# A change to a kernel

A Trainium2 kernel in raw Bass. Each change is traced through the code before it is run; then its result is given, and at the end why.

## The inputs

From the reference program:

~~~python
D_MODEL = 1024
BATCH = 1
SEQ = 256
DEPTH = 1
GRID_W = 64
WIN_H = 8
WIN_W = 16
NA_HEADS = 8
NA_HEAD_DIM = 64
NA_WIDTH = NA_HEADS * NA_HEAD_DIM
SG_GROUPS = 4
SG_GROUP_DIM = 128
SG_WIDTH = SG_GROUPS * SG_GROUP_DIM
SG_CHUNK = 128
IN_COLS = 3 * NA_WIDTH + 2 * SG_WIDTH + 2 * D_MODEL
PEER_HEADS = 8
PEER_N_KEYS = 128
PEER_N_EXPERTS = PEER_N_KEYS * PEER_N_KEYS
PEER_KEY_DIM = 256
PEER_HALF = PEER_KEY_DIM // 2
PEER_TOPK = 16
PEER_BLOCK = 128
DN_ALPHA = (2 * DEPTH) ** 0.25
DN_BETA = (8 * DEPTH) ** -0.25
LN_EPS = 1e-5
kernel_name = "hybrid_natten_sgu_peer_deepnorm"
_drawn_inputs = setup_inputs
def setup_inputs(seed: int = 0) -> dict:
    key = jax.random.key(seed)
    ks = jax.random.split(key, 20)
    f32 = jnp.float32
    nrm = lambda k, shp, sc: jax.random.normal(k, shp, f32) * sc
    L = DEPTH
    return {
        "x": nrm(ks[0], (BATCH, SEQ, D_MODEL), 1.0),
        "w_in": nrm(ks[1], (L, D_MODEL, IN_COLS), D_MODEL ** -0.5),
        "na_rpb": nrm(ks[2], (L, NA_HEADS, 2 * WIN_H - 1, 2 * WIN_W - 1), 0.1),
        "sg_norm_g": 1.0 + nrm(ks[3], (L, SG_WIDTH), 0.02),
        "sg_norm_b": nrm(ks[4], (L, SG_WIDTH), 0.02),
        "sg_spatial_w": nrm(ks[5], (L, SG_GROUPS, SG_CHUNK, SG_CHUNK), SG_CHUNK ** -0.5),
        "sg_spatial_b": 1.0 + nrm(ks[6], (L, SG_GROUPS, SG_CHUNK), 0.02),
        "w_branch_na": nrm(ks[7], (L, NA_WIDTH, D_MODEL), NA_WIDTH ** -0.5),
        "w_branch_sg": nrm(ks[8], (L, SG_WIDTH, D_MODEL), SG_WIDTH ** -0.5),
        "w_out": nrm(ks[9], (L, D_MODEL, D_MODEL), DN_BETA * D_MODEL ** -0.5),
        "ln1_g": 1.0 + nrm(ks[10], (L, D_MODEL), 0.02),
        "ln1_b": nrm(ks[11], (L, D_MODEL), 0.02),
        "peer_wq": nrm(ks[12], (L, D_MODEL, PEER_HEADS * PEER_KEY_DIM), D_MODEL ** -0.5),
        "peer_subkeys1": nrm(ks[13], (L, PEER_N_KEYS, PEER_HALF), PEER_HALF ** -0.5),
        "peer_subkeys2": nrm(ks[14], (L, PEER_N_KEYS, PEER_HALF), PEER_HALF ** -0.5),
        "peer_u": nrm(ks[15], (L, PEER_N_EXPERTS, D_MODEL), D_MODEL ** -0.5),
        "peer_v": nrm(ks[16], (L, PEER_N_EXPERTS, D_MODEL), DN_BETA),
        "ln2_g": 1.0 + nrm(ks[17], (L, D_MODEL), 0.02),
        "ln2_b": nrm(ks[18], (L, D_MODEL), 0.02),
    }
def setup_inputs(seed=0):
    import zlib
    import numpy as np
    out = dict(_drawn_inputs(seed))
    spreads = {}
    factors = {'na_rpb': 2.869,
     'sg_norm_g': 3.716,
     'sg_norm_b': 3.712,
     'sg_spatial_b': 3.512,
     'ln2_g': 2.87,
     'ln2_b': 2.903}
    for name, (base, spread) in spreads.items():
        noise = np.random.default_rng([zlib.crc32(name.encode()), seed]).standard_normal(out[name].shape)
        drawn = base * np.exp(spread * noise) if base else spread * noise
        out[name] = __import__('jax').numpy.asarray(drawn.astype(out[name].dtype))
    for name, factor in factors.items():
        out[name] = (out[name] * factor).astype(out[name].dtype)
    return out
~~~

## The kernel

This version passes the check below. Parts that the changes do not touch are left out, as marked.

~~~python
import math
import concourse.bass as bass
from concourse import mybir
F32 = mybir.dt.float32
F32R = mybir.dt.float32r
U32 = mybir.dt.uint32
ALU = mybir.AluOpType
ACT = mybir.ActivationFunctionType
AX_X = mybir.AxisListType.X
P = 128
D = 1024
T = 256
TB = T // P
KD = D // P
# ... lines 15 to 20 left out
KW = W5 // P
GROUPS = 4
PH = 8
NK = 128
TOPK = 16
SLOTS = PH * TOPK
ALPHA = 2.0 ** 0.25
EPS = 1e-5
LOWEST = -3.0e38
MASKED = -1.0e30
NB = NK
NPRE = 48
GROUP = 4
ROUNDS = (NB - NPRE) // GROUP
BODY = 4
AHEAD = 2
FILLS = 24
# ... lines 38 to 44 stand in the diff
COL0 = {"q": 0, "k": W5, "v": 2 * W5, "su": 3 * W5, "sv": 4 * W5,
        "ga0": 5 * W5, "ga1": 6 * W5, "gb0": 7 * W5, "gb1": 8 * W5}
NHC = 2 * len(CHUNKS)
JOBS = []
for _c, _n in enumerate(CHUNKS):
    if _n in ("na", "sg"):
        JOBS += [(_n + "0", [2 * _c]), (_n + "1", [2 * _c + 1])]
    else:
        JOBS.append((_n, [2 * _c, 2 * _c + 1]))
JOB = {n: j for j, (n, _) in enumerate(JOBS)}
JOB_OF_HC = {h: j for j, (_, hs) in enumerate(JOBS) for h in hs}
LAST_HC = {j: hs[-1] for j, (_, hs) in enumerate(JOBS)}
HC = {n: 2 * c for c, n in enumerate(CHUNKS)}
BIAS_HEADS = ((0, 2), (2, 5), (5, HEADS))
BIAS_RUN = (ROWS - 1) * RPB_W + GRID_W
ATT0 = HC["v"] + 2
MIX0 = HC["sv"] + 5
YSGT0 = MIX0 + 3
OUT_PARTS = [(0, 0, D), (1, 0, D // 2), (1, D // 2, D // 2)]
PICKS_AT = {HC["w1"]: [0, 1], HC["w1"] + 1: [2], HC["w2"] + 1: [3, 4], HC["w3"]: [5]}
ROUTE_AT = {HC["w2"]: 0, HC["w3"] + 1: 1}
# ... lines 66 to 82 left out
def splits_by(cost):
    return int((NPRE - 2) * cost / ALL_COST + 1e-6)
EXP_AFTER = [min(NPRE, 3 + splits_by(batch_costs(n) + pick_costs(6 * BATCHES[n][3]) - pick_costs(6 * BATCHES[n - 1][3])))
# ... lines 86 to 88 left out
def free(ap, *dims, start=0):
    return bass.AP(ap.tensor, ap.offset + start, [list(ap.ap[0]), *[list(d) for d in dims]])
def hybrid_block(nc, x, w_in, na_rpb, sg_norm_g, sg_norm_b, sg_spatial_w, sg_spatial_b, w_branch_na,
# ... lines 92 to 148 left out
    u_raw = sb("u_raw", [P, 4, D], 153 * K1)
    uT_hi = sb("uT_hi", [P, 4, KD, P], 169 * K1, F32R)
    uT_lo = sb("uT_lo", [P, 4, KD, P], 185 * K1, F32R)
    uT_raw = sb("uT_raw", [P, 4, KD, P], 185 * K1)
# ... lines 153 to 176 left out
    shift = small[:, 86:87]
    ln1gT = small[:, 88:96]
    ln1bT = small[:, 96:104]
    ps = nc.psum_tensor("ps", [P, 8, 512], F32).__enter__()
    weights = nc.dram_tensor("expert_weights", (NB * P, T), F32)
    table = weights.ap()
    table_cells = table.rearrange("e t -> (e t)").unsqueeze(1)
    def block_of(n):
        return NB - NPRE // 2 + n if n < NPRE // 2 else n - NPRE // 2
    def acc(j):
        return ps[:, 2 * (j % 2):2 * (j % 2) + 2, :].rearrange("p a b -> p (a b)")
    names = ["x_in0", "x_in1", "rpb_in0", "rpb_in1", "rpb_in2", "ws_in", "bs_in", "sgn_in", "ln1_in", "sk_in", "ln2_in",
             "w_first", "w_second", "w_hi_first", "w_lo_first", "w_in0", "w_in1", "w_hi_done", "w_lo_done", "w_used", "o1_first", "residual", "acc_free0", "acc_free1",
             "pool_done", "mask_done", "ident_ready", "tp_done", "tp_copied", "score_done", "logit_done",
             "max_done", "exp_done", "prob_ready", "probT_done", "probT_copied", "pv_done", "yna_hi_done",
             "yna_lo_done", "mix_done", "sgln_done", "ysg_done", "ysgT_done", "ysgT_hi_done",
             "ysgT_lo_done", "merged_sum", "mrg_hi_done", "mrg_lo_done", "ln_var", "ln_std", "shift_ready", "first_normed", "second_normed", "x1T_done", "scaled", "x1_ready", "ln1T_in",
# ... lines 194 to 200 stand in the diff
    class Chain:
        def __init__(self, eng, sem):
            self.eng, self.sem, self.n = eng, sem, 0
        def step(self, ins):
            ins.then_inc(self.sem, 1)
            self.n += 1
            return self.n
        def wait(self, n=None):
            self.eng.wait_ge(self.sem, self.n if n is None else n)
    u_dram = peer_u[0]
    v_dram = peer_v[0]
    def chunk_source(n):
        if n in COL0:
            return w_in[0, :, COL0[n]:COL0[n] + W5].rearrange("(p k) n -> p k n", p=P)
        if n in ("na", "sg"):
            w = w_branch_na if n == "na" else w_branch_sg
            return w[0].rearrange("(k p) n -> p k n", p=P)
        c = int(n[1]) * W5
        if n[0] == "w":
            return peer_wq[0, :, c:c + W5].rearrange("(p k) n -> p k n", p=P)
        return w_out[0, :, c:c + W5].rearrange("(k p) n -> p k n", p=P)
    def half_source(hc):
        c = hc // 2
        raw = w_raw[:, c % 2, :]
        if CHUNKS[c] in ("na", "sg"):
            return raw.rearrange("p (k n) -> p k n", k=KW)[:, :, (hc % 2) * W5:(hc % 2 + 1) * W5]
        return raw.rearrange("p (k n) -> p k n", k=KD)[:, (hc % 2) * KW:(hc % 2 + 1) * KW, :]
    blocks = nc.Block()
    block = blocks.__enter__()
    @block.sync
    def _(sp):
        def zero_part(n):
            rows = NB * P // ZERO_DMAS
            if n == 0:
                sp.wait_ge(s["zero_set"], 2)
# ... lines 236 to 241 stand in the diff
            dst = w_raw[:, c % 2, :].rearrange("p (k n) -> p k n", k=KW if n in ("na", "sg") else KD)
            if c == 0:
                sp.dma_start(dst[:, 0:KW // 2, :], chunk_source(n)[:, 0:KW // 2, :]).then_inc(s["w_first"], 16)
                for t in range(TB):
                    sp.dma_start(xres[:, t, :], x[0, t * P:(t + 1) * P, :]).then_inc(s[f"x_in{t}"], 16)
                sp.dma_start(dst[:, KW // 2:KW, :], chunk_source(n)[:, KW // 2:KW, :]).then_inc(s["w_second"], 16)
                sp.dma_start(dst[:, KW:KD, :], chunk_source(n)[:, KW:KD, :]).then_inc(s["w_in0"], 16)
            else:
                sp.dma_start(dst, chunk_source(n)).then_inc(s[f"w_in{c % 2}"], 16)
            if c == 0:
                sp.dma_start(ws_raw[:], sg_spatial_w[0].rearrange("g p q -> p g q")).then_inc(s["ws_in"], 16)
                sp.dma_start(sk_raw[:, 0, :], peer_subkeys1[0]).then_inc(s["sk_in"], 16)
                sp.dma_start(sk_raw[:, 1, :], peer_subkeys2[0]).then_inc(s["sk_in"], 16)
            if c == 2:
                sp.dma_start(bsT, sg_spatial_b[0].rearrange("g p -> p g"),
# ... lines 257 to 271 stand in the diff
                sp.dma_start(u_raw[a * Q:(a + 1) * Q, slot, :].rearrange("p (c m) -> p c m", c=NQ), rows[a]) \
                    .then_inc(s[f"u_in{slot}"], 16)
        def load_v(b, slot):
            sp.dma_start(v_raw[:, slot, :], v_dram[bass.ds(b * P, P), :]).then_inc(s[f"v_in{slot}"], 16)
        def load_g_second(b, slot):
            sp.dma_start(g_in[:, slot, P:T], table[bass.ds(b * P, P), P:T]).then_inc(s[f"g_in{slot}"], 16)
        def load_fill(f):
            b, place = f + FILL_BLOCK, f % GROUP
            sp.dma_start(g_fill[:, place, :], table[b * P:(b + 1) * P, 0:P]).then_inc(s[f"g_fill_in{place}"], 16)
# ... lines 281 to 290 stand in the diff
        load_u(block_of(NPRE), 0)
        sp.wait_ge(s["u_read"], NPRE)
        for k in range(1, GROUP):
            load_u_squares(block_of(NPRE + k), k)
        with sp.Fori(0, ROUNDS - 1) as i:
            sp.wait_ge(s["u_read"], i + (NPRE + 1))
            load_u(GROUP * i + block_of(NPRE + GROUP), 0)
            for k in range(1, GROUP):
                sp.wait_ge(s["u_turned"], (GROUP - 1) * i + k)
                load_u_squares(GROUP * i + block_of(NPRE + GROUP + k), k)
        sp.wait_ge(s["scattered0"], 16 * SLOTS)
        sp.wait_ge(s["u_read"], NPRE + ROUNDS)
        load_fill(0)
        for k in range(1, GROUP):
            sp.wait_ge(s["u_turned"], (GROUP - 1) * (ROUNDS - 1) + k)
            load_fill(k)
        for f in range(GROUP, FILLS):
# ... lines 308 to 345 left out
    def _(pool):
# ... lines 347 to 360 left out
        def load_bias(group):
            h0, h1 = BIAS_HEADS[group]
            for r in range(ROWS):
                at = (h0 * RPB_H + WIN_H - ROWS + r) * RPB_W + WIN_W - GRID_W
                src = bass.AP(na_rpb.tensor, na_rpb.offset + at,
# ... lines 366 to 395 left out
        for t, h, k0, k1 in ORDER:
# ... lines 397 to 401 left out
            for k in range(h * TOPK + k0, h * TOPK + k1):
                pool.indirect_dma_start(
                    out=table_cells, out_offset=bass.IndirectOffsetOnAxis(ap=cell[:, t, k:k + 1], axis=0),
# ... lines 405 to 407 left out
    def _(act):
        def split_act(n, first_tp):
            for g in range(4):
                act.wait_ge(s["tp_done"], first_tp + g + 1)
                act.activation(act_hi[:, 2 * g:2 * g + 2, :].rearrange("p a b -> p (a b)"), ps[:, 4 + g, :],
                               ACT.Copy).then_inc(s["act_hi_done"], 1)
        def copy_constants():
            act.wait_ge(s["tp_done"], 5)
            act.activation(wsT[:].rearrange("p a b -> p (a b)"), ps[:, 4, :], ACT.Copy).then_inc(s["tp_copied"], 1)
            act.wait_ge(s["tp_done"], 6)
            act.activation(skT[:].rearrange("p a b -> p (a b)"), ps[:, 5, 0:2 * P], ACT.Copy) \
                .then_inc(s["tp_copied"], 1)
        def free_acc(ins, j):
            ins.then_inc(s[f"acc_free{j % 2}"], 1)
        def evacuate(j):
            name = JOBS[j][0]
            a = acc(j)
            act.wait_ge(s["w_used"], LAST_HC[j] + 1)
            if name in ("q", "k", "v"):
                dst = {"q": qT, "k": kT, "v": v_sb}[name]
                free_acc(act.activation(dst[:].rearrange("p a b -> p (a b)"), a, ACT.Copy), j)
            elif name[0] == "g":
                i = j - JOB["ga0"]
# ... lines 431 to 435 left out
            elif name in ("w0", "w1", "w2", "w3"):
# ... lines 437 to 440 left out
                free_acc(act.activation(pqT[:, i % 2, m0:KW].rearrange("p a b -> p (a b)"), a[:, m0 * T:KW * T],
                                        ACT.Copy), j)
# ... lines 443 to 448 left out
        def copy_probT(h):
# ... lines 450 to 452 left out
            act.activation(probT[:, h % 2].rearrange("p a b -> p (a b)"), ps[:, 5, :], ACT.Copy) \
                .then_inc(s["probT_copied"], 1)
        def yna_split(pair):
            act.wait_ge(s["pv_done"], 2 * pair + 2)
            act.activation(yna_hi[:, pair, :], ps[:, 6, 0:T], ACT.Copy).then_inc(s["yna_hi_done"], 1)
        def ysg_split(b):
            act.wait_ge(s["ysgT_done"], b + 1)
            act.activation(ysgT_hi[:, 2 * b:2 * b + 2, :].rearrange("p a b -> p (a b)"), ps[:, 7, :],
                           ACT.Copy).then_inc(s["ysgT_hi_done"], 1)
        def sqrt_var(n, cols):
            act.wait_ge(s["ln_var"], TB * (n + 1))
            act.activation(rstd[:, 0:cols], mv.rearrange("p (b s) -> p b s", s=2)[:, 0:cols, 1], ACT.Sqrt,
                           bias=eps).then_inc(s["ln_std"], 1)
        def first_query():
            act.wait_ge(s["pq_first"], 1)
            act.activation(pqT[:, 0, 0:2].rearrange("p a b -> p (a b)"), acc(JOB["w0"])[:, 0:2 * T], ACT.Copy) \
                .then_inc(s["pqT_first"], 1)
        def copy_scores(h0, h1):
            act.wait_ge(s["key_scores"], h1)
            act.activation(sc[:, h0:h1].rearrange("p a b c d -> p (a b c d)"),
                           ps[:, 4 + h0 % 2:5 + (h1 - 1) % 2, :].rearrange("p a b -> p (a b)"),
                           ACT.Copy).then_inc(s["sc_copied"], 1)
        def round_uT(read, banks, dst):
# ... lines 476 to 481 stand in the diff
            part = gw[:, t0:t1, h0 * TOPK:h1 * TOPK]
            act.activation(part, part, ACT.Exp).then_inc(s["soft_exp"], 1)
        for hc in range(NHC + 2):
            if hc < NHC:
                c = hc // 2
                if hc == 0:
                    act.wait_ge(s["w_first"], 16)
                    act.activation(w_hi[:, 0, 0:KW // 2], half_source(0)[:, 0:KW // 2], ACT.Copy) \
                        .then_inc(s["w_hi_first"], 1)
                    split_act(0, 0)
                    act.wait_ge(s["w_second"], 16)
                else:
                    act.wait_ge(s[f"w_in{c % 2}"], 16 * (c // 2 + 1))
                if hc >= 2:
                    act.wait_ge(s["w_used"], hc - 1)
                k0 = 0 if hc else KW // 2
                act.activation(w_hi[:, hc % 2, k0:KW], half_source(hc)[:, k0:KW], ACT.Copy).then_inc(s["w_hi_done"], 1)
            if hc == HC["w1"]:
# ... lines 500 to 509 left out
            if 0 <= h < HEADS:
                attention_exp(h)
            if 0 <= h - 2 < HEADS:
                copy_probT(h - 2)
            if h - 4 >= 1 and (h - 4) % 2 == 1 and h - 4 < HEADS:
                yna_split((h - 4) // 2)
            if hc == HC["sv"] + 2:
                sqrt_var(0, TB)
            for b in range(2):
                if hc == YSGT0 + 2 * b + 1:
                    ysg_split(b)
            if hc in (HC["na"] + 2, HC["na"] + 3):
                i = hc - HC["na"] - 2
                act.wait_ge(s["merged_sum"], i + 1)
                act.activation(mrg_hi[:, 4 * i:4 * i + 4, :].rearrange("p a b -> p (a b)"),
                               gates[:, 4 * i:4 * i + 4, :].rearrange("p a b -> p (a b)"), ACT.Copy,
                               scale=0.5).then_inc(s["mrg_hi_done"], 1)
# ... lines 527 to 534 stand in the diff
                    .then_inc(s["second_normed"], 1)
                act.wait_ge(s["ln1T_in"], 32)
                for k in range(KD):
                    act.wait_ge(s["tp_done"], 6 + k // 2 + 1)
                    act.activation(x1T[:, k, :], ps[:, 4 + k // 2, k % 2 * T:(k % 2 + 1) * T], ACT.Identity,
                                   bias=ln1bT[:, k:k + 1], scale=ln1gT[:, k:k + 1]).then_inc(s["x1T_done"], 1)
            if HC["w0"] + 3 <= hc and (hc - HC["w0"] - 3) % 2 == 0 and (hc - HC["w0"] - 3) // 2 < 4:
                i = (hc - HC["w0"] - 3) // 2
                copy_scores(2 * i + (i == 0), 2 * i + 2)
            if ROUTE_AT.get(hc) == 1:
                route_exp(1)
        def gelu(n, bank, b):
            act.wait_ge(s["a_done"], n + 1)
            act.activation(H[:, bass.ds(b * T, T)], ps[:, bank, 0:T], ACT.Gelu_apprx_tanh) \
                .then_inc(s["act_done"], 1)
        def round_turned(turned, slot):
            act.wait_ge(s["u_turned"], turned)
            act.activation(uT_hi[:, slot].rearrange("p a b -> p (a b)"),
# ... lines 553 to 559 stand in the diff
            else:
                round_turned(1, 1)
            gelu(n, n % 2, block_of(n))
        def main_step(i, k, tail):
            if k < 2:
                round_turned((GROUP - 1) * i + (k + 2), k + 2)
            elif not tail:
                if k == 2:
                    round_uT(i + (NPRE + 1), 6, uT_hi[:, 0])
                else:
                    round_turned((GROUP - 1) * i + GROUP, 1)
            else:
                pass
            gelu(GROUP * i + (NPRE + k), 4 + k % 2, GROUP * i + block_of(NPRE + k))
        def round_v(m, k, landed):
            act.wait_ge(s[f"v_in{k}"], landed)
            for d in range(2):
                act.activation(v_hi[:, k, d * 512:(d + 1) * 512], v_raw[:, k, d * 512:(d + 1) * 512],
                               ACT.Copy).then_inc(s["v_hi_done"], 1)
# ... lines 579 to 594 left out
    def _(dve):
        ch = Chain(dve, s["dve"])
        def split_act(first_tp, first_hi):
            for g in range(4):
# ... lines 599 to 601 left out
                dve.tensor_tensor(dst, ps[:, 4 + g, :], hi, ALU.subtract).then_inc(s["act_lo_done"], 1)
# ... lines 603 to 608 left out
        def normed(n, src, g, b, dst, done, gb_in, parts):
            dve.wait_ge(gb_in, 32)
            dve.wait_ge(s["ln_var"], TB * (n + 1))
            for t in range(TB):
                ch.step(dve.scalar_tensor_tensor(dst[:, t, :], src[:, t, :], mv[:, 2 * t:2 * t + 1], g[:],
                                                 ALU.subtract, ALU.mult))
# ... lines 615 to 642 left out
        def yna_split(pair):
            dve.wait_ge(s["yna_hi_done"], pair + 1)
            dve.tensor_tensor(yna_lo[:, pair, :], ps[:, 6, 0:T], yna_hi[:, pair, :].bitcast(F32),
                              ALU.subtract).then_inc(s["yna_lo_done"], 1)
        def gate_spatial(b):
            dve.wait_ge(s["bs_in"], 16)
            dve.wait_ge(s["acc_free%d" % (JOB["su"] % 2)], JOB["su"] // 2 + 1)
# ... lines 650 to 654 left out
        def ysg_split(b):
            dve.wait_ge(s["ysgT_hi_done"], b + 1)
            hi = ysgT_hi[:, 2 * b:2 * b + 2, :].rearrange("p a b -> p (a b)").bitcast(F32)
            dve.tensor_tensor(ysgT_lo[:, 2 * b:2 * b + 2, :].rearrange("p a b -> p (a b)"),
                              ps[:, 7, :], hi, ALU.subtract).then_inc(s["ysgT_lo_done"], 1)
        def merge(j):
# ... lines 661 to 665 left out
            if name[:2] == "sg":
                dve.wait_ge(s[f"acc_free{(JOB['gb1']) % 2}"], JOB["gb1"] // 2 + 1)
                dve.wait_ge(s[f"acc_free{(JOB['gb0']) % 2}"], JOB["gb0"] // 2 + 1)
                dve.scalar_tensor_tensor(gb, gb, 1.0, acc(j), ALU.add, ALU.mult) \
                    .then_inc(s[f"acc_free{j % 2}"], 1)
            else:
                dve.scalar_tensor_tensor(ga, ga, 1.0, acc(j), ALU.add, ALU.mult) \
                    .then_inc(s[f"acc_free{j % 2}"], 1)
                dve.wait_ge(s[f"acc_free{j % 2}"], j // 2 + 1)
                dve.tensor_tensor(ga, ga, gb, ALU.add).then_inc(s["merged_sum"], 1)
        def rest_merged(i):
            dve.wait_ge(s["mrg_hi_done"], i + 1)
            hi = mrg_hi[:, 4 * i:4 * i + 4, :].rearrange("p a b -> p (a b)").bitcast(F32)
            dve.scalar_tensor_tensor(mrg_lo[:, 4 * i:4 * i + 4, :].rearrange("p a b -> p (a b)"),
                                     gates[:, 4 * i:4 * i + 4, :].rearrange("p a b -> p (a b)"), 0.5, hi,
                                     ALU.mult, ALU.subtract).then_inc(s["mrg_lo_done"], 1)
        def residual(i):
            j = JOB["o0"] + i
            for t in range(TB):
# ... lines 685 to 689 left out
                ins = dve.scalar_tensor_tensor(cols, cols, ALPHA, acc(j)[:, t * W5:(t + 1) * W5], ALU.mult, ALU.add)
# ... lines 691 to 693 left out
                else:
                    ins.then_inc(s[f"acc_free{j % 2}"], 1)
                    dve.wait_ge(s[f"acc_free{j % 2}"], j // 2 + 1)
# ... lines 697 to 707 left out
            ch.wait()
            ch.step(dve.max_index(idx[:, 0:8], vals[:, 0:8], src))
            ch.step(dve.match_replace(spare, vals[:, 0:8], src, LOWEST))
            ch.wait()
            ch.step(dve.max(vals[:, 8:16], spare))
            ch.wait()
            ch.step(dve.max_index(idx[:, 8:16], vals[:, 8:16], spare))
        def pick(n):
            h, t, f = n // 6, n // 3 % TB, n % 3
            dve.wait_ge(s["sc_copied"], h // 2 + 2 if h else 1)
            if f < 2:
                top16(topv[:, t, h, f, :], topi[:, t, h, f, :], sc[:, h, t, f, :], sc2[:])
            else:
                ch.wait()
                c = cand[:, t, :]
                a = free(topv[:, t, h, 0, :], (1, TOPK), (0, TOPK))
                b = free(topv[:, t, h, 1, :], (0, TOPK), (1, TOPK))
# ... lines 725 to 730 stand in the diff
                              ps[:, banks:banks + 2, :].rearrange("p a b -> p (a b)"),
                              uT_hi[:, slot].rearrange("p a b -> p (a b)").bitcast(F32), ALU.subtract) \
# ... lines 733 to 739 stand in the diff
            ts, hs = slice(t0, t1), slice(h0, h1)
            heads = h1 - h0
            ks = slice(hs.start * TOPK, hs.stop * TOPK)
            step = lookup_cost(heads) if batch >= EARLY else 0.0
            ch.wait()
            g4 = gw[:, ts, ks].rearrange("p t (h k) -> p t h k", k=TOPK)
            best = free(cv[:, t0, h0, :], (SLOTS, t1 - t0), (TOPK, heads), (0, TOPK))
            dve.tensor_tensor(g4, cv[:, ts, hs, :], best, ALU.subtract).then_inc(s["soft_in"], 1)
            flat = cpos[:, ts, hs, :].rearrange("p t h k -> p t (h k)")
            ch.step(dve.tensor_scalar(chalf[:, 0, ts, hs, :].rearrange("p t h k -> p t (h k)"), flat, 4, None,
                                      ALU.logical_shift_right))
            ch.step(dve.tensor_scalar(chalf[:, 1, ts, hs, :].rearrange("p t h k -> p t (h k)"), flat, TOPK - 1, None,
                                      ALU.bitwise_and))
            ch.step(dve.tensor_copy(topf[:, ts, hs].rearrange("p t h f k -> p t (h f k)"),
                                    topi[:, ts, hs].rearrange("p t h f k -> p t (h f k)")))
            ch.wait()
# ... lines 756 to 792 left out
        for hc in range(NHC + 2):
            if hc < NHC:
                if hc == 0:
                    dve.wait_ge(s["w_hi_first"], 1)
                    dve.tensor_tensor(w_lo[:, 0, 0:KW // 2], half_source(0)[:, 0:KW // 2],
                                      w_hi[:, 0, 0:KW // 2].bitcast(F32), ALU.subtract).then_inc(s["w_lo_first"], 1)
# ... lines 799 to 801 left out
                dve.tensor_tensor(w_lo[:, hc % 2, k0:KW], half_source(hc)[:, k0:KW], w_hi[:, hc % 2, k0:KW].bitcast(F32),
                                  ALU.subtract).then_inc(s["w_lo_done"], 1)
            if hc in (HC["na"] + 2, HC["na"] + 3):
                rest_merged(hc - HC["na"] - 2)
            for j in range(len(JOBS)):
                if LAST_HC[j] == hc - 1:
                    if JOBS[j][0].startswith(("na", "sg")):
                        merge(j)
                    elif JOBS[j][0].startswith("o"):
                        residual(j - JOB["o0"])
# ... lines 812 to 818 left out
            if hc == HC["sv"] + 2:
                dve.wait_ge(s["acc_free%d" % (JOB["sv"] % 2)], JOB["sv"] // 2 + 1)
                for t in range(TB):
                    row_stats(sv_sb, t, 0)
                means_and_variances(1)
            if hc == HC["sv"] + 3:
                normed(0, sv_sb, sgn_g, sgn_b, sv_sb, s["sgln_done"], s["sgn_in"], [(t, 0, W5) for t in range(TB)])
            for b in range(2):
                if hc == MIX0 + b + 1:
                    gate_spatial(b)
                if hc == YSGT0 + 2 * b + 1:
                    ysg_split(b)
            if hc == HC["w0"]:
                means_and_variances(2)
                dve.wait_ge(s["ln_std"], 2)
                ch.step(dve.reciprocal(rstd[:, 0:TB], rstd[:, 0:TB]))
                ch.wait()
                dve.scalar_tensor_tensor(shift, mv[:, 2:3], -1.0, rstd[:, 1:2], ALU.mult, ALU.mult) \
# ... lines 837 to 842 stand in the diff
                    dve.tensor_copy(hi, x1T[:, 2 * g:2 * g + 2, :]).then_inc(s["act_hi_done"], 1)
                    dve.wait_ge(s["act_hi_done"], 4 + g + 1)
                    dve.tensor_tensor(act_lo[:, 2 * g:2 * g + 2, :], x1T[:, 2 * g:2 * g + 2, :], hi.bitcast(F32),
# ... lines 846 to 852 stand in the diff
                for n in PICKS_AT[hc]:
                    pick(n)
            if hc in ROUTE_AT:
                route(ROUTE_AT[hc], 0.0)
        spent = 0.0
        for batch in range(EARLY, len(BATCHES)):
            for n in range(6 * BATCHES[batch][2], 6 * BATCHES[batch][3]):
                pick(n)
                spent = pre_split(spent, PICK_COST[n % 3])
            spent = route(batch, spent)
        def turn(n, slot, landed):
            dve.wait_ge(s[f"u_in{slot}"], landed)
            dve.wait_ge(s["a_done"], n - 3)
            dve.transpose(uT_raw[:, slot].rearrange("p k (c i) -> p c k i", c=NQ),
                          u_raw[:, slot, :].rearrange("p (c j k) -> p c k j", c=NQ, k=KD)).then_inc(s["u_turned"], 1)
        def rest_turned(n, slot):
            dve.wait_ge(s["uT_hi_done"], n + 1)
            dve.tensor_tensor(uT_lo[:, slot].rearrange("p a b -> p (a b)"),
                              uT_raw[:, slot].rearrange("p a b -> p (a b)"),
                              uT_hi[:, slot].rearrange("p a b -> p (a b)").bitcast(F32), ALU.subtract) \
                .then_inc(s["uT_lo_done"], 1)
        with dve.Fori(0, ROUNDS) as i:
            n = GROUP * i + NPRE
            for k in range(1, GROUP):
                before = 8 * NPRE if k == 1 else 0
                turn(n + k, k, 16 * NQ * i + (before + 16 * NQ))
                if k == 1:
                    rest_uT(n, 6, 0)
# ... lines 881 to 883 left out
        def fill_hidden(f, place, landed):
            dve.wait_ge(s[f"g_fill_in{place}"], landed)
            dve.tensor_tensor(g_fill[:, place, :], H[:, bass.ds((f + FILL_BLOCK) * T, P)], g_fill[:, place, :], ALU.mult) \
# ... lines 887 to 890 left out
        def rest_v(m, slot):
            for d in range(2):
                dve.wait_ge(s["v_hi_done"], 2 * m + d + 1)
                dve.tensor_tensor(v_lo[:, slot, d * 512:(d + 1) * 512], v_raw[:, slot, d * 512:(d + 1) * 512],
                                  v_hi[:, slot, d * 512:(d + 1) * 512].bitcast(F32),
                                  ALU.subtract).then_inc(s["v_lo_done"], 1)
        def hidden(m, b, place, landed, head, second):
            c = P if second else 0
            slot = place
            cells = g_in[:, place, c:T]
            dve.wait_ge(s[f"g_in{place}"], landed)
            dve.tensor_tensor(cells, H[:, bass.ds(b * T + c, T - c)], cells, ALU.mult).then_inc(s["hid_m"], 1)
            dve.wait_ge(s["hid_m"], m + 1)
            if not head:
                dve.wait_ge(s["y_done"], m - (BODY - 1))
            dve.tensor_copy(hid_hi[:, slot, c:T], cells).then_inc(s["hid_h"], 1)
            dve.wait_ge(s["hid_h"], m + 1)
            dve.tensor_tensor(hid_lo[:, slot, c:T], cells, hid_hi[:, slot, c:T].bitcast(F32),
                              ALU.subtract).then_inc(s["hid_done"], 1)
        def four(i, head, mixed, ahead=4):
            for k in range(BODY):
                b = BODY * i + (k - FILLS) if not mixed else 3 * i + k if k < 3 else i + FILL_BLOCK
                hidden(BODY * i + k, b, k, 16 * i + 16, head, mixed and k == 3)
                if k < ahead:
                    rest_v(BODY * i + (k + AHEAD), (k + AHEAD) % BODY)
        dve.wait_ge(s["act_done"], NPRE // 2 + BODY)
# ... lines 917 to 936 left out
        def centre(t):
            dve.wait_ge(s["ln_var"], 2 * TB + t + 1)
            ch.step(dve.scalar_tensor_tensor(xres[:, t, :], xres[:, t, :], mv[:, 2 * t:2 * t + 1], ln2g[:],
                                             ALU.subtract, ALU.mult))
# ... lines 941 to 962 left out
    def _(pe):
# ... lines 964 to 982 left out
        def transpose_constants():
            pe.wait_ge(s["act_lo_done"], 2)
# ... lines 985 to 1040 left out
        def key_scores(h):
            i = h // 2
            j = JOB["w0"] + i
            if h == 0:
                pe.wait_ge(s["pqT_first"], 1)
                pe.wait_ge(s["act_lo_done"], 8)
            elif h % 2 == 0 or h == 1:
                pe.wait_ge(s[f"acc_free{j % 2}"], j // 2 + 1)
                if h > 1:
                    pe.wait_ge(s["sc_copied"], i + 1)
            for t in range(TB):
                for f in range(2):
                    c = (t * 2 + f) * NK
                    ins = pe.matmul(ps[:, 4 + h % 2, c:c + NK], pqT[:, i % 2, 2 * (h % 2) + f, t * P:(t + 1) * P],
                                    skT[:, f, :], start=True, stop=True)
            ins.then_inc(s["key_scores"], 1)
        def transpose_u(landed, slot, banks):
            pe.wait_ge(s[f"u_in{slot}"], landed)
            for k in range(KD):
                ins = pe.transpose(ps[:, banks + k // 4, (k % 4) * P:(k % 4 + 1) * P],
                                   columns(u_raw[:, slot, :], k), ident[:])
# ... lines 1062 to 1071 stand in the diff
                first = hc == hcs[0]
                if first and j >= 2:
                    pe.wait_ge(s[f"acc_free{j % 2}"], j // 2)
                if name in ("na0", "sg0"):
                    n = {"na0": ("yna_lo_done", HEADS // 2), "sg0": ("ysgT_lo_done", 2)}[name]
                    pe.wait_ge(s[n[0]], n[1])
                if name == "o0" and first:
                    pe.wait_ge(s["mrg_lo_done"], 1)
                if name == "o0" and not first:
# ... lines 1081 to 1086 stand in the diff
                    pe.wait_ge(s["w_lo_done"], hc + 1)
                a_hi, a_lo = {"n": (yna_hi, yna_lo), "s": (act_hi, act_lo), "o": (mrg_hi, mrg_lo)} \
                    .get(name[0], (act_hi, act_lo))
                if name in ("sg0", "sg1"):
                    a_hi, a_lo = ysgT_hi, ysgT_lo
                k0 = KW * hcs.index(hc)
                natural = name in ("v", "sv", "su", "o0", "o1")
                a = acc(j)
                slot = hc % 2
                columns_of = range(TB if natural else 4)
                for m, ks in [(m, range(KW)) for m in columns_of] if hc not in (0, HC["w0"]) else \
                        [(m, range(k, k + KW // 2)) for k in (0, KW // 2) for m in columns_of]:
                    if hc == 0 and m == 0:
                        pe.wait_ge(s["w_lo_first" if ks.start == 0 else "w_lo_done"], 1)
                        pe.wait_ge(s["act_lo_done"], 1 + ks.start // 2)
                    if hc == HC["w0"] and m == 0:
                        pe.wait_ge(s["act_lo_done"], 5 + ks.start // 2)
                    for k in ks:
                        for part in range(3):
                            ah = (a_hi, a_lo, a_hi)[part]
                            wh = (w_hi, w_hi, w_lo)[part]
                            if natural:
                                dst = a[:, m * W5:(m + 1) * W5]
                                l = ah[:, k0 + k, m * P:(m + 1) * P]
                                r = wh[:, slot, k, :]
                                opens = first and k == 0 and part == 0
                            else:
                                dst = a[:, m * T:(m + 1) * T]
                                l = wh[:, slot, k, m * P:(m + 1) * P]
                                r = ah[:, k0 + k, :]
                                opens = first and k == 0 and part == 0 and m % 2 == 0
# ... lines 1118 to 1121 left out
                    if name == "w0" and hc == hcs[-1] and m == 1:
                        ins.then_inc(s["pq_first"], 1)
                    if name == "w0" and hc == hcs[-1] and m == 2:
                        key_scores(0)
                    if name == "w1" and first and m == 1:
                        key_scores(1)
                ins.then_inc(s["w_used"], 1)
            if hc == 1:
                transpose_constants()
            h = hc - ATT0
            if 0 <= h < HEADS:
                scores(h)
            if 0 <= h - 2 < HEADS:
                transpose_probs(h - 2)
            if 0 <= h - 4 < HEADS:
                times_v(h - 4)
            for b in range(2):
                if hc == MIX0 + b:
                    mix(b)
                if hc == YSGT0 + 2 * b:
                    transpose_ysg(b)
            if hc == HC["o1"] + 1:
                def free_banks():
                    pe.wait_ge(s["ysgT_lo_done"], 2)
# ... lines 1146 to 1152 stand in the diff
        def expert_inputs(slot, bank):
            for k in range(KD):
                for part in range(3):
                    ins = pe.matmul(ps[:, bank, 0:T], (uT_hi, uT_hi, uT_lo)[part][:, slot, k, :],
                                    (act_hi, act_lo, act_hi)[part][:, k, :],
                                    start=(k == 0 and part == 0), stop=(k == KD - 1 and part == 2))
            ins.then_inc(s["a_done"], 1)
        def pre_four(i, head, last):
# ... lines 1161 to 1167 stand in the diff
                expert_inputs(k, k % 2)
        pre_four(0, True, False)
        with pe.Fori(1, NPRE // 4 - 1) as i:
            pre_four(i, False, False)
        pre_four(NPRE // 4 - 1, False, True)
        def main_four(i, last):
            for k in range(GROUP):
                n = GROUP * i + (NPRE + k)
                pe.wait_ge(s["uT_lo_done"], n + 1)
                pe.wait_ge(s["act_done"], n - 1)
                expert_inputs(k, 4 + k % 2)
                if k == 1 and not last:
                    transpose_u(16 * i + (8 * NPRE + 32), 0, 6)
        with pe.Fori(0, ROUNDS - 1) as i:
            main_four(i, False)
        main_four(ROUNDS - 1, True)
        def fill(i, opens=False):
# ... lines 1185 to 1256 left out
~~~

## The check

Each version is built for the chip and then run in the instruction-level simulator with its race detector on. The run must end, and the outputs must be finite and agree with the reference within bounds. A version can fail by a data race, a semaphore race, a deadlock, NaN or inf, wrong values, a read of memory that it has not written, or a refusal by the build. The simulator fills memory that was never written with NaN and refuses most reads of bytes that still belong to an earlier tile.

## Change 1, to the kernel above

~~~diff
--- before.py
+++ after.py
@@ -38,7 +38,8 @@
 FILL_BLOCK = NB - FILLS
 ZEROS = 512
 STARTING = 15
-NORMING = 30
+NORMING = 10
+SAVED = 3
 ZERO_DMAS = 16
 ZERO_AT = {c: 2 if c in (7, 9, 11, 13) else 1 for c in range(4, 16)}
 CHUNKS = ["q", "k", "v", "sv", "su", "ga0", "ga1", "gb0", "gb1", "sg", "na", "o0", "o1", "w0", "w1", "w2", "w3"]
@@ -194,7 +195,7 @@
              "act_hi_done", "act_lo_done", "pq_first", "pqT_first", "key_scores", "sc_copied", "soft_in", "soft_exp", "route_done",
              "zero_set", "zeroed", "scattered0", "scattered1", "g_in0", "g_in1", "g_in2", "g_in3",
              "g_fill_in0", "g_fill_in1", "g_fill_in2", "g_fill_in3", "fill_hid", "fill_done",
-             "u_in0", "u_in1", "u_in2", "u_in3", "v_in0", "v_in1", "v_in2", "v_in3", "u_read", "u_turned", "uT_hi_done", "uT_lo_done", "v_hi_done",
+             "u_in0", "u_in1", "u_in2", "u_in3", "v_in0", "v_in1", "v_in2", "v_in3", "u_read", "saved0", "saved1", "saved2", "u_turned", "uT_hi_done", "uT_lo_done", "v_hi_done",
              "v_lo_done", "a_done", "act_done", "hid_done", "hid_m", "hid_h", "y_first", "y_half", "y_done", "out_ready",
              "stored", "dve"]
     s = {n: nc.semaphore(n).__enter__() for n in names}
@@ -236,6 +237,8 @@
             per = rows * T // P // ZEROS
             part = table[n * rows:(n + 1) * rows, :].rearrange("(p r k) t -> p r (k t)", p=P, r=per)
             sp.dma_start(part, zeros[:].unsqueeze(1).broadcast_to([P, per, ZEROS])).then_inc(s["zeroed"], 16)
+        def load_u(b, slot):
+            sp.dma_start(u_raw[:, slot, :], u_dram[bass.ds(b * P, P), :]).then_inc(s[f"u_in{slot}"], 16)
         for c, n in enumerate(CHUNKS):
             if c >= 2:
                 sp.wait_ge(s["w_lo_done"], 2 * (c - 1))
@@ -257,15 +260,21 @@
                              allow_slow_non_contiguous=True).then_inc(s["bs_in"], 16)
                 sp.dma_start(sgn_g[:], sg_norm_g[0:1, :].broadcast_to([P, W5])).then_inc(s["sgn_in"], 16)
                 sp.dma_start(sgn_b[:], sg_norm_b[0:1, :].broadcast_to([P, W5])).then_inc(s["sgn_in"], 16)
+            n_chunk = n
             for n in range(ZERO_AT.get(c, 0)):
                 zero_part(sum(ZERO_AT.get(before, 0) for before in range(c)) + n)
+            if n_chunk == "w0":
+                sp.wait_ge(s["mrg_lo_done"], 2)
+                for n in range(2):
+                    load_u(block_of(n), n)
+            if n_chunk == "w1":
+                sp.wait_ge(s["u_read"], 1)
+                load_u(block_of(2), 0)
             if c == 5:
                 sp.dma_start(ln1g[:], ln1_g[0:1, :].broadcast_to([P, D])).then_inc(s["ln1_in"], 16)
                 sp.dma_start(ln1b[:], ln1_b[0:1, :].broadcast_to([P, D])).then_inc(s["ln1_in"], 16)
                 sp.dma_start(ln1gT, ln1_g[0].rearrange("(p k) -> p k", k=KD)).then_inc(s["ln1T_in"], 16)
                 sp.dma_start(ln1bT, ln1_b[0].rearrange("(p k) -> p k", k=KD)).then_inc(s["ln1T_in"], 16)
-        def load_u(b, slot):
-            sp.dma_start(u_raw[:, slot, :], u_dram[bass.ds(b * P, P), :]).then_inc(s[f"u_in{slot}"], 16)
         def load_u_squares(b, slot):
             rows = u_dram[bass.ds(b * P, P), :].rearrange("(c i) (a m) -> a i c m", c=NQ, a=NQ)
             for a in range(NQ):
@@ -281,10 +290,7 @@
             load_v(b, place)
         def load_g(b, slot):
             sp.dma_start(g_in[:, slot, :], table[bass.ds(b * P, P), :]).then_inc(s[f"g_in{slot}"], 16)
-        sp.wait_ge(s["mrg_lo_done"], 2)
-        for n in range(2):
-            load_u(block_of(n), n)
-        for n in range(2, NPRE):
+        for n in range(SAVED, NPRE):
             sp.wait_ge(s["u_read"], n - 1)
             load_u(block_of(n), n % 2)
         sp.wait_ge(s["u_read"], NPRE - 1)
@@ -476,6 +482,13 @@
             act.wait_ge(s["u_read"], read + 1)
             act.activation(dst.rearrange("p a b -> p (a b)"), ps[:, banks:banks + 2, :].rearrange("p a b -> p (a b)"),
                            ACT.Copy).then_inc(s["uT_hi_done"], 1)
+        def save_turned(n, j):
+            act.wait_ge(s["u_read"], n + 1)
+            act.activation(uT_raw[:, n].rearrange("p a b -> p (a b)"), acc(j), ACT.Copy).then_inc(s[f"saved{n}"], 1)
+        def round_saved(n):
+            act.wait_ge(s[f"saved{n}"], 1)
+            act.activation(uT_hi[:, n].rearrange("p a b -> p (a b)"), uT_raw[:, n].rearrange("p a b -> p (a b)"),
+                           ACT.Copy).then_inc(s["uT_hi_done"], 1)
         def route_exp(n):
             act.wait_ge(s["soft_in"], n + 1)
             t0, t1, h0, h1 = BATCHES[n]
@@ -527,8 +540,11 @@
             if hc == NHC - 1:
                 act.wait_ge(s["x1_ready"], TB)
                 for n in range(2):
-                    round_uT(n, 6 - 4 * n, uT_hi[:, n])
+                    round_saved(n)
+            if hc == HC["w0"] + 1:
+                save_turned(2, JOB["w1"])
             if hc == HC["w0"]:
+                save_turned(0, JOB["w0"])
                 sqrt_var(1, TB)
                 act.wait_ge(s["shift_ready"], 1)
                 act.activation(xres[:, 1, :], xres[:, 1, :], ACT.Identity, bias=shift, scale=rstd[:, 1:2]) \
@@ -553,7 +569,10 @@
                            uT_raw[:, slot].rearrange("p a b -> p (a b)"), ACT.Copy).then_inc(s["uT_hi_done"], 1)
         for n in range(NPRE):
             if n + 2 <= NPRE:
-                round_uT(n + 2, 6 - 4 * (n % 2), uT_hi[:, (n + 2) % 4])
+                if n + 2 < SAVED:
+                    round_saved(n + 2)
+                else:
+                    round_uT(n + 2, 6 - 4 * (n % 2), uT_hi[:, (n + 2) % 4])
                 for batch, after in enumerate(EXP_AFTER, EARLY):
                     if after == n + 2:
                         route_exp(batch)
@@ -725,6 +744,11 @@
                 ch.step(dve.tensor_tensor(c.rearrange("p (a b) -> p a b", a=TOPK), a, b, ALU.add))
                 ch.wait()
                 top16(cv[:, t, h, :], cpos[:, t, h, :], c, cand2[:])
+        def rest_saved(n):
+            dve.wait_ge(s["uT_hi_done"], n + 1)
+            dve.tensor_tensor(uT_lo[:, n].rearrange("p a b -> p (a b)"), uT_raw[:, n].rearrange("p a b -> p (a b)"),
+                              uT_hi[:, n].rearrange("p a b -> p (a b)").bitcast(F32), ALU.subtract) \
+                .then_inc(s["uT_lo_done"], 1)
         def rest_uT(n, banks, slot):
             dve.wait_ge(s["uT_hi_done"], n + 1)
             dve.tensor_tensor(uT_lo[:, slot].rearrange("p a b -> p (a b)"),
@@ -733,7 +757,10 @@
                 .then_inc(s["uT_lo_done"], 1)
         def pre_split(before, cost):
             for n in range(2 + splits_by(before), 2 + splits_by(before + cost)):
-                rest_uT(n, 6 - 4 * (n % 2), n % 4)
+                if n < SAVED:
+                    rest_saved(n)
+                else:
+                    rest_uT(n, 6 - 4 * (n % 2), n % 4)
             return before + cost
         def route(batch, spent):
             t0, t1, h0, h1 = BATCHES[batch]
@@ -837,6 +864,8 @@
                     .then_inc(s["shift_ready"], 1)
                 dve.tensor_scalar(xres[:, 0, :], xres[:, 0, :], mv[:, 0:1], rstd[:, 0:1], ALU.subtract,
                                   ALU.mult).then_inc(s["first_normed"], 1)
+                dve.wait_ge(s["u_read"], 2)
+                dve.tensor_copy(uT_raw[:, 1].rearrange("p a b -> p (a b)"), acc(JOB["w1"])).then_inc(s["saved1"], 1)
                 for g in range(4):
                     hi = act_hi[:, 2 * g:2 * g + 2, :]
                     dve.wait_ge(s["x1T_done"], 2 * g + 2)
@@ -846,7 +875,7 @@
                                       ALU.subtract).then_inc(s["act_lo_done"], 1)
             if hc == NHC - 1:
                 for n in range(2):
-                    rest_uT(n, 6 - 4 * n, n)
+                    rest_saved(n)
             if HC["w0"] < hc <= HC["w0"] + TB:
                 complete_rows(hc - HC["w0"] - 1)
             if hc in PICKS_AT:
@@ -1062,10 +1091,7 @@
             ins.then_inc(s["u_read"], 1)
         for hc in range(NHC + 2):
             if hc == NHC - 1:
-                pe.wait_ge(s["act_lo_done"], 8)
-                transpose_u(16, 0, 6)
                 pe.wait_ge(s[f"acc_free{JOB['w2'] % 2}"], JOB["w2"] // 2 + 1)
-                transpose_u(16, 1, 2)
             if hc < NHC:
                 j = JOB_OF_HC[hc]
                 name, hcs = JOBS[j]
@@ -1081,6 +1107,8 @@
                     pe.wait_ge(s["mrg_lo_done"], 2)
                 if name == "q":
                     pe.wait_ge(s["act_lo_done"], 1 if first else 4)
+                if name in ("w0", "w1") and first:
+                    pe.wait_ge(s["saved0" if name == "w0" else "saved2"], 1)
                 if name == "w0" and not first:
                     pe.wait_ge(s["act_lo_done"], 8)
                 if hc:
@@ -1146,7 +1174,13 @@
                     pe.wait_ge(s["yna_lo_done"], HEADS // 2)
                     pe.wait_ge(s["probT_copied"], HEADS)
                     keep_busy(NORMING)
+                for n in range(2):
+                    j = JOB[f"w{n}"]
+                    pe.wait_ge(s[f"acc_free{j % 2}"], j // 2)
+                    transpose_u(16, n, 2 * (j % 2))
                 transpose_rows([(s["first_normed"], 1), (s["second_normed"], 1)], free_banks)
+                pe.wait_ge(s["saved1"], 1)
+                transpose_u(32, 0, 2 * (JOB["w1"] % 2))
             if hc >= HC["w0"] + 4 and (hc - HC["w0"]) % 2 == 0:
                 for h in range(hc - HC["w0"] - 2, hc - HC["w0"]):
                     key_scores(h)
@@ -1161,7 +1195,7 @@
             for k in range(4):
                 n = 4 * i + k
                 pe.wait_ge(s["uT_lo_done"], n + 1)
-                if not (last and k == 3):
+                if not (last and k == 3) and not (head and k + 2 < SAVED):
                     transpose_u(32 * i + 16 * ((k + 2) // 2 + 1), k % 2, 6 - 4 * (k % 2))
                 if not (head and k < 2):
                     pe.wait_ge(s["act_done"], n - 1)
~~~

### Trace

1. Hunks in order.
- Constants: `NORMING` 30 to 10; new `SAVED = 3`.
- Semaphores `saved0`, `saved1`, `saved2` added.
- SP: `load_u` defined earlier. In the chunk loop, chunk `w0` loads u blocks 0 and 1 after `mrg_lo_done` 2, and chunk `w1` loads block 2 into slot 0 after `u_read` 1. The later loop starts at 3.
- ACT: `save_turned` copies `acc(j)` to `uT_raw[:, n]`, and `round_saved` rounds `uT_raw` to `uT_hi`. They are placed at hc = w0, w0+1, NHC-1 and the first pre trip.
- DVE: `rest_saved` writes `uT_lo` from `uT_raw`; a copy of block 1 goes to `uT_raw[:, 1]` at hc = w0.
- PE: the two transposes at NHC-1 go; three at hc = o1+1 come; `saved0` and `saved2` waits precede jobs w0 and w1; the pre_four guard changes.

2. Numbers. The printed chunk list gives NHC = 34, HC o1 = 24, w0 = 26, w1 = 28, w3 = 32. JOB: o0 = 13, o1 = 14, w0 = 15, w1 = 16, w2 = 17, w3 = 18. So `acc(15)` and `acc(17)` are banks 2-3; `acc(14)`, `acc(16)` and `acc(18)` are banks 0-1.

3. SP names and order. Does the inner `for n` spoil the chunk test? `n_chunk = n` is taken before `for n in range(ZERO_AT.get(c, 0))`, and both tests use it; nothing later in the body reads `n` as a chunk. At c = 13 SP waits `w_lo_done` 24, issues w0, then waits `mrg_lo_done` 2. Those increments come from `rest_merged` at DVE hc 22 and 23, which need no w0 load. At c = 14 it waits `w_lo_done` 26, issues w1, then waits `u_read` 1. That value needs PE at hc 25, whose weights came from c = 12. No cycle passes through SP.

4. PE at hc 25, first transposes. For n = 0 it waits `acc_free1` at 15 // 2 = 7: jobs 1, 3, ..., 13 give seven frees, the last by the o0 residual at DVE hc 24. For n = 1 it waits `acc_free0` 8: jobs 0 to 14, the last by the o1 residual at DVE hc 26. Can DVE reach hc 26 while PE waits there? DVE first needs `w_hi_done` for hc 26. ACT needs `w_in1` 16*7 = 112 (c = 13, already issued) and `w_used` 25, posted after hc 24. ACT posts that rounding before it enters the hc 26 `save_turned(0, ...)`. The residual therefore runs, and PE proceeds.

5. ACT and DVE at hc 26. `save_turned(0, JOB["w0"])` waits `u_read` 1, which PE gives before it needs the o1 residual. DVE issues variances, reciprocal, shift and `first_normed` before `dve.wait_ge(s["u_read"], 2)`. PE gives `u_read` 2 before `transpose_rows` asks for `first_normed`. Then ACT makes `second_normed`, PE transposes the rows, ACT makes x1T, and DVE runs the hi and lo loop after its copy. No link points backwards.

6. Block 2. After `transpose_rows`, PE waits `saved1`, so DVE has finished reading banks 0-1. `transpose_u(32, 0, 0)` needs `u_in0` 32. Its load waited on `u_read` 1, hence after the first 16 were consumed, so two loads never fill one count. The earlier reader of u slot 0 has finished too. `u_read` becomes 3. ACT at hc 27 runs `save_turned(2, ...)` with a wait for 3; its preceding rounding needs `w_used` 26, posted at PE hc 25 before all the transposes.

7. PSUM overwrite. Job w0 opens banks 2-3 after `saved0`. Job w1 opens banks 0-1 after `saved2`, which comes from ACT hc 27 and needs nothing of PE hc 28. Concurrent pairs include ACT on 2-3 with PE or DVE on 0-1, then ACT on 0-1 with PE on 2-3. The Trainium skill's PSUM page makes bank × quadrant the conflict unit, and these differ. `keep_busy` has its body left out; it stands after waits on readers of 5, 6 and 7, but its bank cannot be confirmed.

8. The removed `act_lo_done` 8 wait at NHC-1 protected banks 6-7 from x1T readers. Is that lost? Job w0 keeps `pe.wait_ge(s["act_lo_done"], 8)`, and act_lo follows `x1T_done` for each group. The first u transpose into 6-7 is block 4, far later. The `acc_free` wait for w2 stays, and covers block 3 into banks 2-3.

9. Pre phase by hand. k = 0 of trip 0: `uT_lo_done` 1, transpose skipped since 2 < 3, expert into bank 0. Has w3 left bank 0? `key_scores(6)` at hc 34 waits `acc_free0` 10, which is the w3 evacuation. k = 1: `uT_lo_done` 2, block 3 from slot 1, `u_in1` 16*(3//2+1) = 32. SP loaded it after `u_read` 2, as the second load of slot 1. k = 2: block 4, `u_in0` 48, loaded after `u_read` 3, third load of slot 0. k = 3: block 5, `u_in1` 48, loaded after `u_read` 4. A middle trip such as i = 5 is untouched, as is the last.

10. ACT in the same phase: `uT_hi_done` 1 and 2 at hc 33, 3 from `round_saved(2)` at n = 0, then gelu 0 on `a_done` 1. At n = 1, `round_uT(3, 2, ...)` waits `u_read` 4, given by PE at k = 1 before expert 1. DVE `pre_split` begins at 2, so `rest_saved(2)` waits for 3, and from 3 on the old path runs with banks 6 - 4*(n % 2). The value-to-bank pairing matches: block 3 in 2-3, block 4 in 6-7.

11. `uT_raw` and `uT_lo` both start at 185 * K1. Does a lo write destroy raw before rounding? `rest_saved(n)` waits `uT_hi_done` n+1, so ACT has finished reading. The subtraction overlays equal addresses element by element, two inputs in fp32. By the Trainium skill's VectorE page `tensor_tensor` has no 2×_2P mode, so no half-way second stream disturbs it. ACT reads `uT_raw[:, 1]` after `saved1`, and its own writes 0 and 2 after `saved0` and `saved2`.

12. Do these earlier writes land on live data? `u_raw` slots 0-1 (153-161 K1) were loaded only after the last chunk; now they are loaded at c = 13. The `mrg_lo_done` 2 wait is retained. `uT_raw` slots 0-2 (185-197 K1) are now written at hc 26-27 instead of 33. The other placements in lines 92 to 148 are left out, so ln1g, x1T, `zeros` or score buffers cannot be excluded there. `uT_hi` keeps its `x1_ready` wait, because rounding stays at NHC-1.

13. Operands: ACT and DVE read PSUM and write fp32 in SBUF, which is legal for both. The semaphore list grows by three, and the printed list stays below the 256 on the core, of which some are reserved. `NORMING` changes only filler work.

14. Weighing. Every printed ordering closes: bank reuse by `saved0`, `saved1`, `saved2`; loads by `u_read`; counts 32 and 48 agree. The riskiest new access is the early write of `uT_raw`, whose neighbours in memory are unseen; on the printed lines its readers are closed by `act.wait_ge(s[f"saved{n}"], 1)`, and in PSUM by `pe.wait_ge(s["saved1"], 1)`. If it fails, a race over an overlaid buffer would be the likeliest way. The forecast is a pass.

Verdict before the run: it passes the check (chance of passing: 77 in 100).

### Result

The version passed the check. It also gave the right result on a Trainium2 chip.

## Why change 1 passed

A near version deadlocked:

~~~text
DeadlockException: Deadlock detected!
simulate(): machine quiescent with 37 timeline(s) still parked — deadlock:
  core 0 I-179: parked on SemWait { wait: SyncWait { sync_type: semaphore, id: 118, ant_name: Some("w_lo_done"), wait_mode: sem_ge_imm, wait_value: Some(28), wait_reg: None }, receive_overhead_ns: 0 }
  core 0 I-1892: parked on SemWait { wait: SyncWait { sync_type: semaphore, id: 188, ant_name: Some("u_read"), wait_mode: sem_ge_imm, wait_value: Some(1), wait_reg: None }, receive_overhead_ns: 8 }
[cut]
~~~

From that version to this one:

~~~diff
--- before.py
+++ after.py
@@ -238,4 +238,6 @@
             part = table[n * rows:(n + 1) * rows, :].rearrange("(p r k) t -> p r (k t)", p=P, r=per)
             sp.dma_start(part, zeros[:].unsqueeze(1).broadcast_to([P, per, ZEROS])).then_inc(s["zeroed"], 16)
+        def load_u(b, slot):
+            sp.dma_start(u_raw[:, slot, :], u_dram[bass.ds(b * P, P), :]).then_inc(s[f"u_in{slot}"], 16)
         for c, n in enumerate(CHUNKS):
             if c >= 2:
@@ -259,6 +261,14 @@
                 sp.dma_start(sgn_g[:], sg_norm_g[0:1, :].broadcast_to([P, W5])).then_inc(s["sgn_in"], 16)
                 sp.dma_start(sgn_b[:], sg_norm_b[0:1, :].broadcast_to([P, W5])).then_inc(s["sgn_in"], 16)
+            n_chunk = n
             for n in range(ZERO_AT.get(c, 0)):
                 zero_part(sum(ZERO_AT.get(before, 0) for before in range(c)) + n)
+            if n_chunk == "w0":
+                sp.wait_ge(s["mrg_lo_done"], 2)
+                for n in range(2):
+                    load_u(block_of(n), n)
+            if n_chunk == "w1":
+                sp.wait_ge(s["u_read"], 1)
+                load_u(block_of(2), 0)
             if c == 5:
                 sp.dma_start(ln1g[:], ln1_g[0:1, :].broadcast_to([P, D])).then_inc(s["ln1_in"], 16)
@@ -266,6 +276,4 @@
                 sp.dma_start(ln1gT, ln1_g[0].rearrange("(p k) -> p k", k=KD)).then_inc(s["ln1T_in"], 16)
                 sp.dma_start(ln1bT, ln1_b[0].rearrange("(p k) -> p k", k=KD)).then_inc(s["ln1T_in"], 16)
-        def load_u(b, slot):
-            sp.dma_start(u_raw[:, slot, :], u_dram[bass.ds(b * P, P), :]).then_inc(s[f"u_in{slot}"], 16)
         def load_u_squares(b, slot):
             rows = u_dram[bass.ds(b * P, P), :].rearrange("(c i) (a m) -> a i c m", c=NQ, a=NQ)
@@ -283,8 +291,5 @@
         def load_g(b, slot):
             sp.dma_start(g_in[:, slot, :], table[bass.ds(b * P, P), :]).then_inc(s[f"g_in{slot}"], 16)
-        sp.wait_ge(s["mrg_lo_done"], 2)
-        for n in range(2):
-            load_u(block_of(n), n)
-        for n in range(2, NPRE):
+        for n in range(SAVED, NPRE):
             sp.wait_ge(s["u_read"], n - 1)
             load_u(block_of(n), n % 2)
~~~

The easiest place to break was the SP queue. The saved transposes now stand inside the weight loop, at hc 25 on PE, and their copies at hc 26 and 27 on ACT and hc 26 on DVE, so their u blocks must be issued before SP waits for weight progress that lies behind them. At chunk `w0` SP issues blocks 0 and 1 after `mrg_lo_done` 2. At `w1` it waits `u_read` 1 and issues block 2, before chunk `w2` at c = 15 waits `w_lo_done` 28.

The near version issued these loads only after the chunk loop. Its message shows waits on `w_lo_done` 28 and `u_read` 1. The first is SP at c = 15. The second is `save_turned(0, JOB["w0"])` on ACT: the only other wait for `u_read` 1 in that version is SP's own, behind the loop in which SP is parked. Behind that wait ACT never reaches `sqrt_var(1, TB)`, so DVE stops at `ln_std` 2 in hc 26. It has then given 27 `w_lo_done`, and the 28th belongs to hc 27. SP never reaches the loads, PE cannot transpose, and the circle closes.

In the passing version `w_lo_done` 26 comes from DVE hc 25, and `mrg_lo_done` 2 from hc 23, so neither of these SP waits depends on u data. The wait for `u_read` 1 before block 2 needs only block 0, which SP has already issued. The deciding rule is in the code: SP's waits run in program order. The message confirms it.

The trace in hindsight. The forecast was right. Step 3 decided it, placing the loads ahead of any wait that needs them; steps 4 to 6 followed the PE, ACT and DVE links. It did not work out the later `w_lo_done` 28 wait that the near version stuck on. Step 12 is false in "now written at hc 26-27 instead of 33" for slot 2: before, block 2's bytes there were first written as `uT_lo` by `pre_split`, after the hc loop; only slots 0 and 1 were written at 33. Steps 7 and 12 rested on left-out lines: the banks of `keep_busy` and the placements in SBUF. The pass leaves no checker fault there.

To carry over. When work that consumes a DMA is moved earlier into a loop, check that the issuing queue reaches that load before any of its own waits whose increments lie behind the moved work, and compute the first such wait value.
